# A change to a kernel

A Trainium2 kernel in Tile. Each change is traced through the code before it is run; then its result is given, and at the end why.

## The inputs

From the reference program:

~~~python
D_MODEL = 1024
BATCH = 1
SEQ = 1024
DEPTH = 2
CTX_LEN = 256
GRID_W = 64
N_EVEN = (DEPTH + 1) // 2
N_ODD = DEPTH // 2
NORM_EPS = 1e-6
F32 = jnp.float32
LRU_WIDTH = D_MODEL
LRU_HEADS = 8
LRU_HEAD_DIM = LRU_WIDTH // LRU_HEADS
LRU_CONV = 4
LRU_C = 8.0
S5_WIDTH = D_MODEL // 2
S5_GROUP = 16
S5_GROUPS = S5_WIDTH // S5_GROUP
S5_STATE = 64
S5_DT_MIN = 1e-3
S5_DT_MAX = 1e-1
EVEN_SPLITS = (LRU_WIDTH, 2 * LRU_WIDTH, 2 * LRU_WIDTH + S5_WIDTH)
EVEN_IN = 2 * LRU_WIDTH + 2 * S5_WIDTH
EVEN_MIX = LRU_WIDTH + S5_WIDTH
MLA_HEADS = 8
MLA_Q_RANK = 384
MLA_KV_RANK = 256
MLA_NOPE = 128
MLA_ROPE = 64
MLA_V = 128
MLA_WIDTH = MLA_HEADS * MLA_V
MLA_SPLITS = (MLA_Q_RANK, MLA_Q_RANK + MLA_KV_RANK, MLA_Q_RANK + MLA_KV_RANK + MLA_ROPE)
MLA_IN = MLA_Q_RANK + MLA_KV_RANK + MLA_ROPE + MLA_WIDTH
MLA_SCALE = 1.0 / math.sqrt(MLA_NOPE + MLA_ROPE)
ROPE_AXIS = MLA_ROPE // 2
ROPE_BASE = 10000.0
Q_BLOCK = 128
kernel_name = 'hybrid_rglru_s5_mla_prefix_dit'
~~~

The reference program's inputs, by name, type and shape:

~~~text
x: float32 [1, 1024, 1024]
c: float32 [1, 1024]
ctx: float32 [1, 256, 1024]
c_ctx: float32 [1024]
norm_g: float32 [2, 1024]
mod_w: float32 [2, 1024, 3072]
mod_b: float32 [2, 3072]
ev_w_in: float32 [1, 1024, 3072]
lru_conv_w: float32 [1, 4, 1024]
lru_conv_b: float32 [1, 1024]
lru_wr: float32 [1, 2, 8, 128, 128]
lru_br: float32 [1, 2, 1024]
lru_wi: float32 [1, 2, 8, 128, 128]
lru_bi: float32 [1, 2, 1024]
lru_lam: float32 [1, 2, 1024]
s5_lam_re: float32 [1, 2, 32, 64]
s5_lam_im: float32 [1, 2, 32, 64]
s5_log_dt: float32 [1, 2, 32, 64]
s5_b_re: float32 [1, 2, 32, 64, 16]
s5_b_im: float32 [1, 2, 32, 64, 16]
s5_c_re: float32 [1, 2, 32, 16, 64]
s5_c_im: float32 [1, 2, 32, 16, 64]
s5_d: float32 [1, 32, 16]
s5_glu_w: float32 [1, 512, 512]
s5_glu_b: float32 [1, 512]
ev_w_out: float32 [1, 1536, 1024]
mla_w_in: float32 [1, 1024, 1728]
mla_q_norm: float32 [1, 384]
mla_w_uq: float32 [1, 384, 1536]
mla_kv_norm: float32 [1, 256]
mla_w_ukv: float32 [1, 256, 2048]
mla_w_out: float32 [1, 1024, 1024]
final_g: float32 [1024]
~~~

## The kernel

This version passes the check below. Parts that the changes do not touch are left out, as marked.

~~~python
import math
from contextlib import ExitStack
import numpy as np
import concourse.bass as bass
import concourse.tile as tile
from concourse import mybir
F32 = mybir.dt.float32
F32R = mybir.dt.float32r
AF = mybir.ActivationFunctionType
ALU = mybir.AluOpType
PSUM = bass.MemoryType.PSUM
DRAM = bass.MemoryType.DRAM
NCTX, NLAT, NT = 256, 1024, 1280
BLK = ((0, 256), (256, 512), (768, 512))
SEG = ((0, 256, 1), (256, 1024, 0))
CH, NCH = 8, 160
EXT = NCH + 32
MAGIC = 1.5 * 2.0 ** 23
TWO_PI = float(np.float32(6.283185))
ONE_PI = TWO_PI / 2
INV_2PI = 1.0 / (2.0 * math.pi)
C1 = 6.28125
C2 = float(np.float32(np.round((2 * math.pi - C1) * 2 ** 21) / 2 ** 21))
C3 = 2 * math.pi - C1 - C2
EPS = 1e-6
SCALE = 1.0 / math.sqrt(192.0)
def shape_constants():
    ident = np.eye(128, dtype=np.float32)
# ... lines 29 to 56 left out
ROPE_ORDER = np.concatenate([np.arange(0, 16), np.arange(32, 48), np.arange(16, 32), np.arange(48, 64)])
# ... lines 58 to 61 left out
    def chan(a):
        return a.reshape(*a.shape[:-1], -1, 128)
    def wtiles(w, n=128):
        k, m = w.shape
        return w.reshape(k // 128, 128, m // n, n).transpose(2, 1, 0, 3)
    def states(a):
        return a[0].transpose(0, 2, 1).reshape(128, 32)
# ... lines 69 to 104 left out
class Kernel:
    def __init__(self, ctx, tc, t):
        self.tc, self.nc, self.t = tc, tc.nc, t
        self.const = ctx.enter_context(tc.tile_pool(name="const", bufs=1))
        self.dram = ctx.enter_context(tc.tile_pool(name="dram", bufs=1, space=DRAM))
        self.n = 0
    def pool(self, name, side="left", space=None):
        kw = {"space": space} if space else {"side": side}
        return self.tc.alloc_tile_pool(name=name, bufs=1, **kw)
    def tl(self, pool, shape, tag, bufs, dtype=F32):
        self.n += 1
        return pool.tile(shape, dtype, name=f"{tag}_{self.n}", tag=tag, bufs=bufs)
    def big(self, shape=(128, NT), dtype=F32, name="b"):
        self.n += 1
        return self.slots.tile(list(shape), dtype, name=f"{name}_{self.n}", tag="big", bufs=self.nslots)
    def far(self, shape=(128, NT), dtype=F32, name="f"):
        self.n += 1
        return self.rslots.tile(list(shape), dtype, name=f"{name}_{self.n}", tag="far", bufs=16)
    def bank(self, shape, tag, bufs):
        return self.tl(self.ps, shape, tag, bufs)
    def split(self, raw, pool, tag, bufs, shape):
        nc = self.nc
        self.n += 1
        hi = pool.tile(shape, F32R, name=f"{tag}_hi_{self.n}", tag=tag + "h", bufs=bufs)
        nc.scalar.copy(hi, raw)
        lo = pool.tile(shape, F32R, name=f"{tag}_lo_{self.n}", tag=tag + "l", bufs=bufs)
        nc.vector.tensor_sub(lo, raw, hi.bitcast(F32))
        return hi, lo
    def weights(self, src, k, n=128):
        nc = self.nc
        self.n += 1
        raw = self.wp.tile([128, k, n], F32, name=f"wraw_{self.n}", tag="wraw", bufs=2)
        nc.sync.dma_start(raw, src)
        return self.split(raw, self.wp, "w", 2, [128, k, n])
    def mm3(self, out, w, x, start, stop):
        mm = self.nc.tensor.matmul
        mm(out, w[0], x[0], start=start, stop=False)
        mm(out, w[0], x[1], start=False, stop=False)
        mm(out, w[1], x[0], start=False, stop=stop)
    def load_const(self):
        nc, t = self.nc, self.t
        def ld(name):
            a = self.const.tile(list(t[name].shape), F32, name=f"c_{name}", tag=f"c_{name}")
            nc.sync.dma_start(a, t[name])
            return a
# ... lines 150 to 153 left out
        self.ident = ld("ident")
        self.lru, self.dmask, self.s5d = ld("lru"), ld("dmask"), ld("s5d")
        c = self.const
        self.ones = c.tile([128, 128], F32, name="ones")
        nc.vector.memset(self.ones, 1.0)
        self.eps = c.tile([128, 1], F32, name="eps")
        nc.vector.memset(self.eps, EPS)
        self.half_pi = c.tile([128, 1], F32, name="half_pi")
        nc.vector.memset(self.half_pi, math.pi / 2)
        self.cs = c.tile([128, 8, 32], F32, name="cs")
        nc.vector.memset(self.cs, 0.0)
        nc.scalar.activation(self.cs[:, :, 0:2], self.cT, AF.Silu)
    def modulate(self, parts, out):
        nc, t = self.nc, self.t
        pm = self.bank([128, 512], "s5", 2)
# ... lines 169 to 178 left out
        pt = self.bank([128, 4, 4, 32], "s5", 2)
# ... lines 180 to 186 left out
    def norm_scale(self, mod_sc, layer):
        g = self.gains[:, 8 * layer:8 * layer + 8]
        for i in range(2):
            self.nc.vector.scalar_tensor_tensor(mod_sc[:, i], mod_sc[:, i], 1.0, g, ALU.add, ALU.mult)
    def rstd_from(self, banks, out, n, off=0):
        nc = self.nc
        for ps, s, z in banks:
            nc.scalar.activation(out[:, s:s + z], ps[:, 0:z], AF.Sqrt, bias=self.eps, scale=1.0 / n)
        nc.vector.reciprocal(out, out)
    def s5_setup(self):
        nc, t, c, sp = self.nc, self.t, self.const, self.sp
        tt, ts, stt = nc.vector.tensor_tensor, nc.vector.tensor_scalar, nc.vector.scalar_tensor_tensor
        LR, LI, LD = self.s5p[:, 0], self.s5p[:, 1], self.s5p[:, 2]
        sm = sp.tile([128, 12, 32], F32, name="s5small")
        dt, lr, th, n_, u, den, nr, fr, fi, x1, x2 = (sm[:, i] for i in range(11))
        self.s5_rho = c.tile([128, 32], F32, name="s5rho")
        self.s5_u8 = c.tile([128, 32], F32, name="s5u8")
# ... lines 204 to 212 left out
        NP = 19
        v = sp.tile([128, 32, NP], F32, name="s5v")
        w = sp.tile([128, 32, NP], F32, name="s5w")
# ... lines 216 to 221 left out
        sn = sp.tile([128, 32, NP], F32, name="s5sin")
        hs = sp.tile([128, 32, NP], F32, name="s5half")
        nc.scalar.activation(sn, v, AF.Sin, scale=TWO_PI)
        nc.scalar.activation(hs, v, AF.Sin, scale=ONE_PI)
# ... lines 226 to 247 left out
        bcp = sp.tile([128, 2, 32, 16], F32, name="s5b")
        nc.sync.dma_start(bcp, t["s5bc"][:, 0:2])
        ccp = sp.tile([128, 2, 32, 16], F32, name="s5c")
        nc.sync.dma_start(ccp, t["s5bc"][:, 2:4])
        bb = sp.tile([128, 2, 33, 16], F32, name="s5bb")
        nc.vector.memset(bb[:, :, 32], 0.0)
        tmp = sp.tile([128, 2, 32, 16], F32, name="s5tmp", tag="pad", bufs=2)
# ... lines 255 to 262 left out
        for k in range(2):
            p = sp.tile([128, 32, 32], F32, name=f"s5pad{k}", tag="pad", bufs=2)
# ... lines 265 to 268 left out
        scr = self.dram.tile([16, 128, 5, 2, 128], F32, name="s5scr")
# ... lines 270 to 273 left out
        for ch in range(4):
            g0 = 8 * ch
            gs = slice(g0, g0 + 8)
            for k in range(2):
                V = self.big([128, 8, 8, 16], name="s5V")
# ... lines 279 to 283 left out
                for q in range(2):
# ... lines 285 to 287 left out
                    st = sp.tile([128, 4, 128], F32, name=f"s5st{ch}{k}{q}", tag="st", bufs=2)
# ... lines 289 to 293 left out
            for k in range(2):
                C = self.big([128, 8, 9, 16], name="s5C")
# ... lines 296 to 307 left out
            for q in range(2):
                pk = self.bank([128, 144], "g", 3)
                for g4 in range(4):
                    g = g0 + 4 * q + g4
                    o = pk[32 * g4:32 * g4 + 32]
                    for k in range(2):
                        C = Cs[k][:, 4 * q + g4].rearrange("p m h -> p (m h)")
                        nc.tensor.matmul(o[:, 16:144], pads[k][:, g], C[:, 16:144], start=(k == 0), stop=(k == 1))
                    for k in range(2):
                        both = bb[:, k, g:g + 2].rearrange("p g h -> p (g h)")
                        nc.tensor.matmul(o[:, 0:16], both, Cs[k][:, 4 * q + g4, 0], start=(k == 0), stop=(k == 1))
                Q = 2 * ch + q
                nc.scalar.copy(Kt[:, Q], pk)
                stt(Kt[:, Q, 0:16], self.dmask, self.s5d[:, Q:Q + 1], Kt[:, Q, 0:16], ALU.mult, ALU.add)
        dst = scr[:, :, 4].rearrange("(q b) p g n -> p q b g n", b=2)
# ... lines 323 to 328 left out
    def norm0(self):
        nc, t = self.nc, self.t
        self.sh0 = self.const.tile([128, 2, 8], F32, name="sh0")
        self.sc0 = self.const.tile([128, 2, 8], F32, name="sc0")
# ... lines 333 to 338 left out
        self.norm_scale(self.sc0, 0)
        st = [self.bank([128, z], "g", 3) for _, z in BLK]
        for kt in range(8):
            sq = self.big([128, NT], name="sq")
            nc.scalar.activation(sq, xt[kt], AF.Square)
            for (s, z), p in zip(BLK, st):
                nc.tensor.matmul(p, self.ones, sq[:, s:s + z], start=(kt == 0), stop=(kt == 7))
        rstd = self.big([128, NT], name="rstd0")
        self.rstd_from([(p, s, z) for (s, z), p in zip(BLK, st)], rstd, 1024)
        self.n0 = []
        for kt in range(8):
            x = xt[kt]
            hi = self.far(dtype=F32R, name="n0hi")
            lo = self.far(dtype=F32R, name="n0lo")
            for s, z, i in SEG:
                e = slice(s, s + z)
                nc.vector.scalar_tensor_tensor(x[:, e], x[:, e], self.sc0[:, i, kt:kt + 1], rstd[:, e], ALU.mult, ALU.mult)
                sh = self.sh0[:, i, kt:kt + 1]
                nc.scalar.activation(hi[:, e], x[:, e], AF.Identity, bias=sh)
                nc.vector.scalar_tensor_tensor(lo[:, e], x[:, e], sh, hi.bitcast(F32)[:, e], ALU.add, ALU.subtract)
            self.n0.append((hi, lo))
    def w_in(self, nt, evac, tag="mm"):
        w = self.weights(self.t["w_in"][nt], 8)
        for s, z in BLK:
            p = self.bank([128, z], tag, 3)
            for kt in range(8):
                self.mm3(p, (w[0][:, kt], w[1][:, kt]), tuple(a[:, s:s + z] for a in self.n0[kt]), kt == 0, kt == 7)
            evac(p, s, z)
    def ub(self, i):
        nc = self.nc
        u = self.big([128, CH, NCH], name="uT")
        def evac(p, s, z):
            nc.scalar.copy(u[:, :, s // CH:(s + z) // CH], p.rearrange("p (c j) -> p j c", j=CH))
        self.w_in(16 + i, evac, "mm" if i % 2 == 0 else "g")
        nc.gpsimd.dma_start(self.udr[128 * i:128 * i + 128], u)
    def lru_prep(self):
        nc = self.nc
        lam = self.lru[:, :, 5:7]
        sp = self.const.tile([128, 4, 8, 2], F32, name="lrusp")
        e, s, s2, q = (sp[:, i] for i in range(4))
        tt, ts, stt = nc.vector.tensor_tensor, nc.vector.tensor_scalar, nc.vector.scalar_tensor_tensor
        nc.scalar.activation(e, lam, AF.Abs)
        nc.scalar.activation(e, e, AF.Exp, scale=-1.0)
        ts(s, e, 2.0, None, ALU.add)
        nc.vector.reciprocal(s, s)
        tt(s, s, e, ALU.mult)
        tt(s2, s, s, ALU.mult)
# ... lines 386 to 392 left out
        self.lru_s = self.const.tile([128, 2, 8, 2], F32, name="lrus")
        ts(self.lru_s[:, 0], q, -8.0, None, ALU.mult)
        ts(self.lru_s[:, 1], q, 4.0, None, ALU.mult)
    def head_in(self, h):
# ... lines 397 to 400 left out
        def evac(p, s, z):
            nc.scalar.copy(x[:, s:s + z], p)
            nc.scalar.activation(u[:, s:s + z], p, AF.Identity, bias=cw(4), scale=cw(2))
        self.w_in(h, evac)
        stt = nc.vector.scalar_tensor_tensor
        for s, z, _ in SEG:
# ... lines 407 to 409 left out
        uh = self.big([128, NT], F32R, name="uh")
        nc.scalar.copy(uh, u)
        ul = self.big([128, NT], F32R, name="ul")
        nc.vector.tensor_sub(ul, u, uh.bitcast(F32))
        sg = self.big([128, NT], name="sg")
        def evac_g(p, s, z):
            nc.scalar.activation(sg[:, s:s + z], p, AF.Silu)
        self.w_in(8 + h, evac_g)
        return u, (uh, ul), sg
    def head_mix(self, h, u, us, sg):
        nc = self.nc
        stt, scan = nc.vector.scalar_tensor_tensor, nc.vector.tensor_tensor_scan
        ri = []
        for d in range(2):
            raw = self.tl(self.sp, [128, 2, 128], "gwraw", 3)
            nc.sync.dma_start(raw, self.t["gate_w"][h, :, 2 * d:2 * d + 2])
            gw = self.split(raw, self.sp, "gw", 3, [128, 2, 128])
            r = self.big([128, NT], name="r")
            i = self.big([128, NT], name="i")
            for q, o in ((0, r), (1, i)):
                for s, z in BLK:
                    p = self.bank([128, z], "g", 3)
                    self.mm3(p, (gw[0][:, q], gw[1][:, q]), tuple(a[:, s:s + z] for a in us), True, True)
                    k = 7 + 2 * d + q
                    nc.scalar.activation(o[:, s:s + z], p, AF.Sigmoid, bias=self.lru[:, h, k:k + 1])
            ri.append((r, i))
        ab = []
        for d in range(2):
            r, i = ri[d]
            a = self.big([128, NT], name="a")
            nc.scalar.activation(a, r, AF.Exp, scale=self.lru_s[:, 0, h, d:d + 1])
            nc.scalar.activation(r, r, AF.Tanh, scale=self.lru_s[:, 1, h, d:d + 1])
            ab.append(a)
        for d in range(2):
# ... lines 444 to 460 left out
    def s5_batch(self, b):
        nc, sp = self.nc, self.sp
        tt, ts, scan = nc.vector.tensor_tensor, nc.vector.tensor_scalar, nc.vector.tensor_tensor_scan
        def tl(shape, tag, bufs=1):
            return sp.tile(shape, F32, name=f"{tag}_{b}", tag=tag, bufs=bufs)
        w = tl([128, 5, 2, 128], "s5wt", 2)
        nc.sync.dma_start(w, self.s5scr[b])
        U = tl([128, 2, NCH], "U", 2)
        for g in range(2):
            c0 = (2 * b + g) * 16
            nc.sync.dma_start(U[:, g], self.udr[c0:c0 + 16].rearrange("h j c -> j h c"))
        v = tl([128, 2, NCH], "v")
        cos = tl([128, 2, NCH], "cos")
        sn = tl([128, 2, 2, NCH], "sin")
        gs = slice(2 * b, 2 * b + 2)
        tt(v, self.s5_u8[:, gs].unsqueeze(2).to_broadcast([128, 2, NCH]),
           self.tau.unsqueeze(1).to_broadcast([128, 2, NCH]), ALU.mult)
        ts(cos, v, MAGIC, -MAGIC, ALU.add, ALU.add)
        tt(v, v, cos, ALU.subtract)
        nc.scalar.activation(sn[:, 0], v, AF.Sin, scale=TWO_PI)
        nc.scalar.activation(sn[:, 1], v, AF.Sin, scale=-TWO_PI)
        nc.scalar.activation(cos, v, AF.Abs)
        nc.scalar.activation(cos, cos, AF.Sin, scale=-TWO_PI, bias=self.half_pi)
        rho = tl([128, 2, 2, EXT], "rho")
        for g in range(2):
            nc.scalar.activation(rho[:, :, g], self.mask.unsqueeze(1).to_broadcast([128, 2, EXT]), AF.Copy,
                                 scale=self.s5_rho[:, 2 * b + g:2 * b + g + 1])
        cosb = cos.unsqueeze(1).to_broadcast([128, 2, 2, NCH])
        S = tl([128, 2, 2, NCH], "S")
        for g in range(2):
            p = self.bank([128, 2, NCH], "s5", 2)
            for k in range(2):
                nc.tensor.matmul(p[:, k], w[:, k, g], U[:, g], start=True, stop=True)
            nc.scalar.copy(S[:, :, g], p)
        t2 = tl([128, 2, 2, NCH], "t2")
        G = tl([128, 2, 2, EXT], "G")
        tt(t2, sn, S[:, ::-1], ALU.mult)
        tt(S, S, cosb, ALU.mult)
        tt(G[:, :, :, 0:NCH], S, t2, ALU.add)
        nc.scalar.copy(G[:, :, :, NCH:EXT], G[:, :, :, 0:32])
        H = tl([128, 4 * EXT + 2], "H")
        fl = lambda a: a.rearrange("p k g c -> p (k g c)")
# ... lines 503 to 506 left out
        nc.gpsimd.memset(Hv[64:128, :, :, EXT - 1:EXT], 0.0)
        nc.scalar.copy(Hv[64:128, :, :, 0:32], Hv[64:128, :, :, NCH:EXT])
        Hn = Hv[:, :, :, 0:NCH]
        tt(t2, sn[:, ::-1], Hn[:, ::-1], ALU.mult)
        R = tl([128, 2, 2, NCH], "S")
        tt(R, Hn, cosb, ALU.mult)
        tt(R, R, t2, ALU.add)
        p = self.bank([128, 2, NCH], "s5", 2)
        for g in range(2):
            nc.tensor.matmul(p[:, g], w[:, 4, g], U[:, g], start=True, stop=False)
            nc.tensor.matmul(p[:, g], w[:, 2, g], R[:, 0, g], start=False, stop=False)
            nc.tensor.matmul(p[:, g], w[:, 3, g], R[:, 1, g], start=False, stop=True)
        y = tl([128, 2, NCH], "y")
        nc.scalar.copy(y, p)
        for g in range(2):
            c0 = (2 * b + g) * 16
            nc.gpsimd.dma_start(self.ydr[c0:c0 + 16].rearrange("h j c -> j h c"), y[:, g])
    def s5_gate(self):
        nc = self.nc
        sgb = []
        for i in range(4):
            s_ = self.big([128, CH, NCH], name="sgb")
            def evac(p, s, z, s_=s_):
                nc.scalar.activation(s_[:, :, s // CH:(s + z) // CH], p.rearrange("p (c j) -> p j c", j=CH), AF.Silu)
            self.w_in(20 + i, evac)
            sgb.append(s_)
        return sgb
    def s5_out(self, sgb):
        nc = self.nc
        ys = []
        for i in range(4):
# ... lines 538 to 540 left out
            yh = self.big([128, NT], F32R, name="yh")
            nc.scalar.copy(yh, y)
            yl = self.big([128, NT], F32R, name="yl")
            nc.vector.tensor_sub(yl, y, yh.bitcast(F32))
            ys.append((y, yh, yl))
        for i in range(4):
            w = self.weights(self.t["glu_w"][i], 4)
            g = self.big([128, NT], name="glu")
            for s, z in BLK:
                p = self.bank([128, z], "g", 3)
                for kt in range(4):
                    self.mm3(p, (w[0][:, kt], w[1][:, kt]), (ys[kt][1][:, s:s + z], ys[kt][2][:, s:s + z]), kt == 0, kt == 3)
                nc.scalar.activation(g[:, s:s + z], p, AF.Sigmoid, bias=self.gains[:, 29 + i:30 + i])
            nc.vector.tensor_mul(g, g, ys[i][0])
            m = self.big([128, NT], name="mixb")
            nc.vector.tensor_mul(m.rearrange("p (c j) -> p j c", j=CH), g.rearrange("p (j c) -> p j c", j=CH), sgb[i])
            self.mix[8 + i] = self.split_big(m)
    def split_big(self, m, width=NT, alloc=None):
        nc, alloc = self.nc, alloc or self.big
        hi = alloc([128, width], F32R, name="hi")
        nc.scalar.copy(hi, m)
        lo = alloc([128, width], F32R, name="lo")
        nc.vector.tensor_sub(lo, m, hi.bitcast(F32))
        return hi, lo
    def layer0(self):
        nc, tc = self.nc, self.tc
        self.udr = self.dram.tile([512, CH, NCH], F32, name="udr")
        self.ydr = self.dram.tile([512, CH, NCH], F32, name="ydr")
        self.mixdr = self.dram.tile([8, 128, NT], F32, name="mixdr")
        self.x1dr = self.dram.tile([8, 128, NT], F32, name="x1dr")
        self.slots, self.nslots = self.pool("L"), 11
# ... lines 572 to 579 left out
        for i in range(4):
            self.ub(i)
        prev = None
        for h in range(8):
            cur = self.head_in(h)
            if prev is not None:
                self.head_mix(h - 1, *prev)
            self.s5_batch(2 * h)
            self.s5_batch(2 * h + 1)
            prev = cur
        self.head_mix(7, *prev)
        self.sp.release()
        self.slots.release()
        self.slots, self.nslots = self.pool("B"), 19
# ... lines 594 to 603 left out
        self.gt0, self.sh1, self.sc1, self.gt1 = (k.tile([128, 2, 8], F32, name=n) for n in ("gt0", "sh1", "sc1", "gt1"))
# ... lines 605 to 608 left out
    def out0(self):
# ... lines 610 to 612 left out
        for dt in range(8):
            ws = [self.weights(self.t["w_out"][dt, :, 6 * i:6 * i + 6], 6) for i in range(2)]
            xr = self.big([128, NT], name="xr")
            nc.sync.dma_start(xr, self.t["xT"][dt])
            for (s, z), i in zip(BLK, (1, 0, 0)):
                p = self.bank([128, z], "mm", 3)
                for n, kt in enumerate(order):
                    w = ws[kt // 6]
                    self.mm3(p, (w[0][:, kt % 6], w[1][:, kt % 6]), tuple(a[:, s:s + z] for a in self.mix[kt]), n == 0, n == 11)
                nc.vector.scalar_tensor_tensor(xr[:, s:s + z], p, self.gt0[:, i, dt:dt + 1], xr[:, s:s + z], ALU.mult, ALU.add)
            nc.gpsimd.dma_start(self.x1dr[dt], xr)
# ... lines 624 to 630 left out
        banks = []
        for s, z in BLK:
            p = self.bank([128, z], "g", 3)
            nc.tensor.matmul(p, self.ones, acc[:, s:s + z], start=True, stop=True)
            banks.append((p, s, z))
        self.rstd_from(banks, self.rstd1, 1024)
    def norm1(self):
        nc = self.nc
        self.n1 = []
        for dt in range(8):
            al = self.big if dt < 3 else self.far
            hi = al([128, NT + 2], F32R, name="n1hi")
            lo = al([128, NT + 2], F32R, name="n1lo")
            x = self.big([128, NT + 2], name="n1x")
            nc.sync.dma_start(x[:, 0:256], self.x1dr[dt, :, 0:256])
            nc.sync.dma_start(x[:, 258:], self.x1dr[dt, :, 256:])
            nc.vector.tensor_copy(x[:, 256:258], self.sh1[:, ::-1, dt])
            nc.scalar.copy(hi[:, 256:258], x[:, 256:258])
            nc.vector.tensor_sub(lo[:, 256:258], x[:, 256:258], hi.bitcast(F32)[:, 256:258])
            for s, z, i in ((0, 256, 1), (258, NLAT, 0)):
                e = slice(s, s + z)
                sc = self.sc1[:, i, dt:dt + 1]
                nc.scalar.activation(hi[:, e], x[:, e], AF.Copy, scale=sc)
                nc.vector.scalar_tensor_tensor(lo[:, e], x[:, e], sc, hi.bitcast(F32)[:, e], ALU.mult, ALU.subtract)
            self.n1.append((hi, lo))
    def proj1(self, nt, lat):
        nc = self.nc
        w = self.weights(self.t["mla_in"][nt], 8)
        n = NLAT if lat else NT
        o = self.big([128, n], name="pr")
        bias = self.wp.tile([128, 2], F32, name=f"bias{nt}", tag="bias", bufs=4)
        off = NCTX if lat else 0
        if lat:
            blocks = [(256 + 342 * i, 342) for i in range(3)]
        else:
            blocks = [(0, 258), (258, 512), (770, 512)]
        for s, z in blocks:
            p = self.bank([128, z], "mm", 3)
            for kt in range(8):
                self.mm3(p, (w[0][:, kt], w[1][:, kt]), tuple(a[:, s:s + z] for a in self.n1[kt]), kt == 0, kt == 7)
            if s <= 256 < s + z:
                nc.vector.tensor_copy(bias, p[:, 256 - s:258 - s])
            for a, b in ((s, min(s + z, 256)), (max(s, 258), s + z)):
                if a < b:
                    t0 = a - (2 if a >= 258 else 0)
                    nc.vector.tensor_mul(o[:, t0 - off:t0 - off + b - a], p[:, a - s:b - s], self.rstd1[:, t0:t0 + b - a])
        return o, bias
    def low_rank(self, nts, lat, g0):
        nc = self.nc
        n = NLAT if lat else NT
        segs = ((0, NLAT, 1),) if lat else ((0, NCTX, 0), (NCTX, NLAT, 1))
        blocks = ((0, 512), (512, 512)) if lat else BLK
        os = []
        banks = [self.bank([128, z], "g", 3) for _, z in blocks]
        for m, nt in enumerate(nts):
            o, bias = self.proj1(nt, lat)
            sq = self.big([128, n], name="sq")
            for s, z, i in segs:
                nc.vector.tensor_scalar(o[:, s:s + z], o[:, s:s + z], bias[:, i:i + 1], None, ALU.add)
            nc.scalar.activation(sq, o, AF.Square)
            for (s, z), p in zip(blocks, banks):
                nc.tensor.matmul(p, self.ones, sq[:, s:s + z], start=(m == 0), stop=(m == len(nts) - 1))
            os.append(o)
        r = self.big([128, n], name="rq")
        self.rstd_from([(p, s, z) for (s, z), p in zip(blocks, banks)], r, 128 * len(nts))
        res = []
        for m, o in enumerate(os):
            nc.vector.scalar_tensor_tensor(o, o, self.gains[:, g0 + m:g0 + m + 1], r, ALU.mult, ALU.mult)
            res.append(self.split_big(o, n, self.far if lat else self.big))
        return res
    def rope(self, dst, src, s):
        nc = self.nc
        sw = self.big([128, NLAT], name="sw")
        nc.vector.stream_shuffle(sw, src[:, s:s + NLAT], [(i + 16) % 32 for i in range(32)])
        nc.vector.tensor_mul(sw, sw, self.rope_t[1])
        nc.vector.tensor_mul(dst[:, s:s + NLAT], src[:, s:s + NLAT], self.rope_t[0])
        nc.vector.tensor_add(dst[:, s:s + NLAT], dst[:, s:s + NLAT], sw)
    def layer1(self):
# ... lines 709 to 715 left out
        self.gdr = self.dram.tile([8, 128, NLAT], F32, name="gdr")
        kr, bias = self.proj1(0, False)
        for s, z, i in ((0, NCTX, 0), (NCTX, NLAT, 1)):
            nc.vector.tensor_scalar(kr[:, s:s + z], kr[:, s:s + z], bias[:, i:i + 1], None, ALU.add)
        self.rope(kr, kr, NCTX)
        self.kr = self.split_big(kr)
        self.ckv = self.low_rank((1, 2), False, 27)
        self.cq = self.low_rank((3, 4, 5), True, 24)
        for h in range(8):
            g, bias = self.proj1(6 + h, True)
            nc.scalar.activation(g, g, AF.Silu, bias=bias[:, 1:2])
            nc.gpsimd.dma_start(self.gdr[h], g)
        self.queries()
    def make_q(self, nt):
        w = self.weights(self.t["w_uq"][nt], 3)
        for s in (0, 512):
            p = self.bank([128, 512], "mm", 3)
            for kt in range(3):
                self.mm3(p, (w[0][:, kt], w[1][:, kt]), tuple(a[:, s:s + 512] for a in self.cq[kt]), kt == 0, kt == 2)
            yield slice(s, s + 512), p
    def queries(self):
        nc = self.nc
        self.qdr = self.dram.tile([8, 128, 2, NLAT], F32R, name="qdr")
        self.qrdr = self.dram.tile([8, 128, NLAT], F32R, name="qrdr")
        for pr in range(4):
            q = self.big([128, NLAT], name="qr")
            for e, p in self.make_q(8 + pr):
                nc.scalar.copy(q[:, e], p)
            self.rope(q, q, 0)
            hi, lo = self.split_big(q, NLAT)
            for r in range(2):
                d = self.qrdr[2 * pr + r]
                own, other = slice(64 * r, 64 * r + 64), slice(64 - 64 * r, 128 - 64 * r)
                nc.gpsimd.dma_start(d[own], hi[own])
                nc.gpsimd.dma_start(d[other], lo[own])
            for h in (2 * pr, 2 * pr + 1):
                qh, ql = self.big([128, NLAT], F32R, name="qh"), self.big([128, NLAT], F32R, name="ql")
                for e, p in self.make_q(h):
                    nc.scalar.copy(qh[:, e], p)
                    nc.vector.tensor_sub(ql[:, e], p, qh.bitcast(F32)[:, e])
                nc.gpsimd.dma_start(self.qdr[h, :, 0], qh)
                nc.gpsimd.dma_start(self.qdr[h, :, 1], ql)
    def load_q(self, h):
        nc = self.nc
        q = []
        for i in range(2):
            q.append(self.tl(self.at, [128, NLAT], "q", 4, F32R))
            nc.gpsimd.dma_start(q[i], self.qdr[h, :, i])
        qr = self.tl(self.at, [128, NLAT], "qr", 2, F32R)
        nc.gpsimd.dma_start(qr, self.qrdr[h])
        sg = self.big([128, NLAT], name="sgl")
        nc.sync.dma_start(sg, self.gdr[h])
        return q, qr, sg
    def make_v(self, pr, res):
        nc = self.nc
        w = self.weights(self.t["w_uv"][pr], 2, 256)
        def piece(t):
            p = self.bank([128, 256], "pt", 2)
            for kt in range(2):
                x = tuple(a[:, 128 * t:128 * t + 128] for a in self.ckv[kt])
                self.mm3(p, x, (w[0][:, kt], w[1][:, kt]), kt == 0, kt == 1)
            v = self.tl(self.at, [128, 2, 256], "v", 20, F32R)
            nc.scalar.copy(v[:, 0], p)
            nc.vector.tensor_sub(v[:, 1], p, v.bitcast(F32)[:, 0])
            res[t] = (v[:, 0], v[:, 1])
        return [lambda t=t: piece(t) for t in range(10)]
    def make_k(self, h):
        nc = self.nc
        w = self.weights(self.t["w_uk"][h], 2)
        kh, kl = self.big(dtype=F32R, name="kh"), self.big(dtype=F32R, name="kl")
        def piece(s, z):
            p = self.bank([128, z], "pt", 2)
            for kt in range(2):
                self.mm3(p, (w[0][:, kt], w[1][:, kt]), tuple(a[:, s:s + z] for a in self.ckv[kt]), kt == 0, kt == 1)
            nc.scalar.copy(kh[:, s:s + z], p)
            nc.vector.tensor_sub(kl[:, s:s + z], p, kh.bitcast(F32)[:, s:s + z])
        return (kh, kl), [lambda b=b: piece(*b) for b in BLK]
    def attention(self):
        nc = self.nc
        self.rslots.release()
        self.at = self.pool("at", "right")
        self.odr = self.dram.tile([8, 128, NLAT], F32, name="odr")
        SS = self.tl(self.ps, [128, 2560], "S", 1)
        place = ((0, (256, 512, 0), (768, 512, 512), (0, 256, 1024)), (1280, (256, 512, 256), (768, 512, 768), (0, 256, 0)))
        units = [(h, p) for h in range(8) for p in range(NLAT // 256)]
        st = {}
        mm = nc.tensor.matmul
        def score_part(u, e, n, sm):
            h, p_ = u
            k, q, qr, _, _ = st[h]
            hb = 64 * (h % 2)
            base, *parts = place[e]
            s, z, off = parts[n]
            c0 = 256 * p_ + 128 * e
            qs, ks = slice(c0, c0 + 128), slice(s, s + z)
            d = SS[:, base + off:base + off + z]
            mm(d, q[0][:, qs], k[0][:, ks], start=True, stop=False)
            mm(d, q[0][:, qs], k[1][:, ks], start=False, stop=False)
            mm(d, q[1][:, qs], k[0][:, ks], start=False, stop=False)
            mm(d, qr[:, qs], self.kr[0][:, ks], start=False, stop=False)
            mm(d, qr[hb:hb + 64, qs], self.kr[1][hb:hb + 64, ks], start=False, stop=True)
            nc.vector.reduce_max(sm[:, n:n + 1], d, axis=mybir.AxisListType.X)
        def softmax(e, sm):
            base, *parts = place[e]
            nc.vector.reduce_max(sm[:, 3:4], sm[:, 0:3], axis=mybir.AxisListType.X)
            nc.vector.tensor_scalar(sm[:, 4:5], sm[:, 3:4], -SCALE, None, ALU.mult)
            P = self.big(name="P")
            nc.scalar.activation(P, SS[:, base:base + 1280], AF.Exp, bias=sm[:, 4:5], scale=SCALE, accum_out=sm[:, 5:6])
            nc.vector.reciprocal(sm[:, 6:7], sm[:, 5:6])
            nc.vector.tensor_scalar(P, P, sm[:, 6:7], None, ALU.mult)
            return P, parts
        def flip(sc, t2):
            pt = self.bank([128, 2, 2, 128], "pt", 2)
            for i in range(2):
                for e in range(2):
                    key = 128 * (2 * t2 + i)
                    P, parts = sc[e]
                    off = next(o_ + key - s for s, z, o_ in parts if s <= key < s + z)
                    nc.tensor.transpose(pt[:, i, e], P[:, off:off + 128], self.ident)
            ph = self.tl(self.at, [128, 2, 256], "ph", 3, F32R)
            pl = self.tl(self.at, [128, 2, 256], "pl", 3, F32R)
            ptv = pt.rearrange("p i e q -> p i (e q)")
            nc.scalar.copy(ph, ptv)
            nc.vector.tensor_sub(pl, ptv, ph.bitcast(F32))
            return ph, pl
        def weigh(u, pv, t2, pp, vs):
            h = u[0]
            for i in range(2):
                t = 2 * t2 + i
                vv = tuple(a[:, 128 * (h % 2):128 * (h % 2) + 128] for a in vs[h // 2][t])
                self.mm3(pv, vv, (pp[0][:, i], pp[1][:, i]), t == 0, t == 9)
        def finish(u, pv):
            h, p_ = u
            _, _, _, sg, o = st[h]
            cs = slice(256 * p_, 256 * p_ + 256)
            nc.vector.tensor_mul(o[:, cs], pv, sg[:, cs])
            if p_ == 3:
                nc.gpsimd.dma_start(self.odr[h], o)
        with self.tc.manual_schedule():
            extra = []
            def fill(n=1):
                for _ in range(n):
                    if extra:
                        extra.pop(0)()
            vs = {0: [None] * 10}
            for f in self.make_v(0, vs[0]):
                f()
            st[0] = self.load_q(0)
            kk, fs = self.make_k(0)
            for f in fs:
                f()
            st[0] = (kk, *st[0], self.big([128, NLAT], name="oh"))
            prev = None
            for n in range(len(units) + 1):
                u = units[n] if n < len(units) else None
                if u and u[0] < 7:
                    h = u[0] + 1
                    if u[1] == 0:
                        nq = self.load_q(h)
                        if h % 2 == 0:
                            vs[h // 2] = [None] * 10
                            vfs = self.make_v(h // 2, vs[h // 2])
                    if u[1] == 1:
                        nk, fs = self.make_k(h)
                        extra += fs
                        st[h] = (nk, *nq, self.big([128, NLAT], name="oh"))
                    if h % 2 == 0:
                        extra += vfs[:3]
                        vfs = vfs[3:]
                if u:
                    sm = [self.tl(self.at, [128, 8], "sm", 6) for _ in range(2)]
                    score_part(u, 0, 0, sm[0])
                    score_part(u, 0, 1, sm[0])
                if prev:
                    pu, sc, late = prev
                    if late:
                        late()
                    fill()
                    pv = self.bank([128, 256], "pv", 1)
                    pp = {0: flip(sc, 0)}
                    pp[1] = flip(sc, 1)
                if u:
                    score_part(u, 0, 2, sm[0])
                    P0 = softmax(0, sm[0])
                if prev:
                    weigh(pu, pv, 0, pp[0], vs)
                    pp[2] = flip(sc, 2)
                if u:
                    score_part(u, 1, 0, sm[1])
                if prev:
                    weigh(pu, pv, 1, pp[1], vs)
                    pp[3] = flip(sc, 3)
                fill()
                if u:
                    score_part(u, 1, 1, sm[1])
                if prev:
                    weigh(pu, pv, 2, pp[2], vs)
                    pp[4] = flip(sc, 4)
                if u:
                    score_part(u, 1, 2, sm[1])
                    P1 = softmax(1, sm[1])
                if prev:
                    weigh(pu, pv, 3, pp[3], vs)
                fill()
                if prev:
                    def late_(pu=pu, pv=pv, x=pp[4]):
                        weigh(pu, pv, 4, x, vs)
                        finish(pu, pv)
                    if not u:
                        late_()
                else:
                    late_ = None
                if u:
                    prev = (u, (P0, P1), late_)
        self.at.release()
    def out1(self):
        nc = self.nc
        self.rslots = self.pool("D", "right")
        os = []
        for h in range(8):
            o = self.big([128, NLAT], name="o")
            nc.sync.dma_start(o, self.odr[h])
            os.append(self.split_big(o, NLAT, self.far))
        xs = []
        st = [self.bank([128, 512], "g", 3) for _ in range(2)]
        for dt in range(8):
            w = self.weights(self.t["w_o"][dt], 8)
            x = self.big([128, NLAT], name="x1")
            nc.sync.dma_start(x, self.x1dr[dt, :, NCTX:])
            sq = self.big([128, NLAT], name="sq2")
            for b in range(2):
                s = 512 * b
                p = self.bank([128, 512], "mm", 3)
                for kt in range(8):
                    self.mm3(p, (w[0][:, kt], w[1][:, kt]), tuple(a[:, s:s + 512] for a in os[kt]), kt == 0, kt == 7)
                nc.vector.scalar_tensor_tensor(x[:, s:s + 512], p, self.gt1[:, 0, dt:dt + 1], x[:, s:s + 512], ALU.mult, ALU.add)
                nc.scalar.activation(sq[:, s:s + 512], x[:, s:s + 512], AF.Square)
                nc.tensor.matmul(st[b], self.ones, sq[:, s:s + 512], start=(dt == 0), stop=(dt == 7))
            xs.append(x)
        r = self.big([128, NLAT], name="rf")
        for b in range(2):
            s = 512 * b
            nc.scalar.activation(r[:, s:s + 512], st[b], AF.Sqrt, bias=self.eps, scale=1.0 / 1024)
            nc.vector.reciprocal(r[:, s:s + 512], r[:, s:s + 512])
            for dt in range(8):
                x = xs[dt]
                nc.vector.scalar_tensor_tensor(x[:, s:s + 512], x[:, s:s + 512], self.gains[:, 16 + dt:17 + dt], r[:, s:s + 512], ALU.mult, ALU.mult)
                nc.sync.dma_start(self.t["out"][dt, :, s:s + 512], x[:, s:s + 512])
        self.slots.release()
        self.rslots.release()
        self.wp.release()
def program(tc, t, upto=None):
    with ExitStack() as ctx:
        k = Kernel(ctx, tc, t)
        for phase in ((k.load_const, k.layer0, k.layer1), (k.attention,), (k.out1,)):
            with tc.tile_pool(name="ps", bufs=1, space=PSUM) as k.ps:
                for step in phase:
                    step()
def kernel(**inputs):
    import concourse.bacc as bacc
    from concourse.bass_utils import run_bass_kernel_spmd
    arrays = lay_out(**{k: np.asarray(v) for k, v in inputs.items()})
    nc = bacc.Bacc("TRN2", target_bir_lowering=False, num_devices=1)
    t = {k: nc.dram_tensor(f"in_{k}", a.shape, F32, kind="ExternalInput").ap() for k, a in arrays.items()}
    t["out"] = nc.dram_tensor("out_xT", (8, 128, NLAT), F32, kind="ExternalOutput").ap()
    with tile.TileContext(nc) as tc:
        program(tc, t)
    r = run_bass_kernel_spmd(nc, [{f"in_{k}": a for k, a in arrays.items()}], core_ids=[0])
    return np.ascontiguousarray(r.results[0]["out_xT"].reshape(1024, NLAT).T)[None]
~~~

## The check

Each version is built for the chip and then run in the instruction-level simulator with its race detector on. The run must end, and the outputs must be finite and agree with the reference within bounds. A version can fail by a data race, a semaphore race, a deadlock, NaN or inf, wrong values, a read of memory that it has not written, or a refusal by the build. The simulator fills memory that was never written with NaN and refuses most reads of bytes that still belong to an earlier tile. Tile gives a tile its slot at its first write; tiles of one tag take their slots in the order in which the code first writes them, while other ready work may be reordered; a deadlock over slots is found when the kernel is built.

## Change 1, to the kernel above

~~~diff
--- before.py
+++ after.py
@@ -795,55 +795,68 @@
         self.rslots.release()
         self.at = self.pool("at", "right")
         self.odr = self.dram.tile([8, 128, NLAT], F32, name="odr")
-        SS = self.tl(self.ps, [128, 2560], "S", 1)
-        place = ((0, (256, 512, 0), (768, 512, 512), (0, 256, 1024)), (1280, (256, 512, 256), (768, 512, 768), (0, 256, 0)))
         units = [(h, p) for h in range(8) for p in range(NLAT // 256)]
         st = {}
         mm = nc.tensor.matmul
-        def score_part(u, e, n, sm):
+        def products(u, e, d, s, z):
             h, p_ = u
             k, q, qr, _, _ = st[h]
             hb = 64 * (h % 2)
-            base, *parts = place[e]
-            s, z, off = parts[n]
             c0 = 256 * p_ + 128 * e
             qs, ks = slice(c0, c0 + 128), slice(s, s + z)
-            d = SS[:, base + off:base + off + z]
             mm(d, q[0][:, qs], k[0][:, ks], start=True, stop=False)
             mm(d, q[0][:, qs], k[1][:, ks], start=False, stop=False)
             mm(d, q[1][:, qs], k[0][:, ks], start=False, stop=False)
             mm(d, qr[:, qs], self.kr[0][:, ks], start=False, stop=False)
             mm(d, qr[hb:hb + 64, qs], self.kr[1][hb:hb + 64, ks], start=False, stop=True)
-            nc.vector.reduce_max(sm[:, n:n + 1], d, axis=mybir.AxisListType.X)
-        def softmax(e, sm):
-            base, *parts = place[e]
-            nc.vector.reduce_max(sm[:, 3:4], sm[:, 0:3], axis=mybir.AxisListType.X)
-            nc.vector.tensor_scalar(sm[:, 4:5], sm[:, 3:4], -SCALE, None, ALU.mult)
-            P = self.big(name="P")
-            nc.scalar.activation(P, SS[:, base:base + 1280], AF.Exp, bias=sm[:, 4:5], scale=SCALE, accum_out=sm[:, 5:6])
-            nc.vector.reciprocal(sm[:, 6:7], sm[:, 5:6])
-            nc.vector.tensor_scalar(P, P, sm[:, 6:7], None, ALU.mult)
-            return P, parts
-        def flip(sc, t2):
-            pt = self.bank([128, 2, 2, 128], "pt", 2)
-            for i in range(2):
-                for e in range(2):
-                    key = 128 * (2 * t2 + i)
-                    P, parts = sc[e]
-                    off = next(o_ + key - s for s, z, o_ in parts if s <= key < s + z)
-                    nc.tensor.transpose(pt[:, i, e], P[:, off:off + 128], self.ident)
-            ph = self.tl(self.at, [128, 2, 256], "ph", 3, F32R)
-            pl = self.tl(self.at, [128, 2, 256], "pl", 3, F32R)
-            ptv = pt.rearrange("p i e q -> p i (e q)")
-            nc.scalar.copy(ph, ptv)
-            nc.vector.tensor_sub(pl, ptv, ph.bitcast(F32))
-            return ph, pl
-        def weigh(u, pv, t2, pp, vs):
+        class Rows:
+            def __init__(r, u, e):
+                r.u, r.e = u, e
+                r.sm = self.tl(self.at, [128, 12], "sm", 6)
+                r.S = [None] * 3
+            def lat(r, n):
+                r.S[n] = self.bank([128, 512], "S", 4)
+                products(r.u, r.e, r.S[n], BLK[n][0], 512)
+            def top(r, n):
+                nc.vector.reduce_max(r.sm[:, n:n + 1], r.S[n], axis=mybir.AxisListType.X)
+            def exps(r):
+                sm = r.sm
+                nc.vector.reduce_max(sm[:, 3:4], sm[:, 0:3], axis=mybir.AxisListType.X)
+                nc.vector.tensor_scalar(sm[:, 4:5], sm[:, 3:4], -SCALE, None, ALU.mult)
+                r.P = self.big(name="P")
+                for n, (s, z) in enumerate(BLK):
+                    nc.scalar.activation(r.P[:, s:s + z], r.S[n], AF.Exp, bias=sm[:, 4:5], scale=SCALE,
+                                         accum_out=sm[:, 5 + n:6 + n])
+            def normalise(r):
+                sm = r.sm
+                nc.vector.reduce_sum(sm[:, 8:9], sm[:, 5:8], axis=mybir.AxisListType.X)
+                nc.vector.reciprocal(sm[:, 9:10], sm[:, 8:9])
+                nc.vector.tensor_scalar(r.P, r.P, sm[:, 9:10], None, ALU.mult)
+        def ctx_scores(rows):
+            c = self.bank([128, 2, 256], "Sc", 1)
+            for r in rows:
+                r.S[0] = c[:, r.e]
+                products(r.u, r.e, r.S[0], 0, 256)
+        class Flip:
+            def __init__(f, rows, t2):
+                f.t2 = t2
+                f.pt = self.bank([128, 2, 2, 128], "pt", 2)
+                for i in range(2):
+                    for r in rows:
+                        key = 128 * (2 * t2 + i)
+                        nc.tensor.transpose(f.pt[:, i, r.e], r.P[:, key:key + 128], self.ident)
+                f.ptv = f.pt.rearrange("p i e q -> p i (e q)")
+                f.hi = self.tl(self.at, [128, 2, 256], "ph", 3, F32R)
+                f.lo = self.tl(self.at, [128, 2, 256], "pl", 3, F32R)
+                nc.scalar.copy(f.hi, f.ptv)
+            def rest(f):
+                nc.vector.tensor_sub(f.lo, f.ptv, f.hi.bitcast(F32))
+        def weigh(u, pv, f):
             h = u[0]
             for i in range(2):
-                t = 2 * t2 + i
+                t = 2 * f.t2 + i
                 vv = tuple(a[:, 128 * (h % 2):128 * (h % 2) + 128] for a in vs[h // 2][t])
-                self.mm3(pv, vv, (pp[0][:, i], pp[1][:, i]), t == 0, t == 9)
+                self.mm3(pv, vv, (f.hi[:, i], f.lo[:, i]), f.t2 + i == 0, t == 9)
         def finish(u, pv):
             h, p_ = u
             _, _, _, sg, o = st[h]
@@ -869,64 +882,77 @@
             for n in range(len(units) + 1):
                 u = units[n] if n < len(units) else None
                 if u and u[0] < 7:
-                    h = u[0] + 1
+                    h, nxt = u[0] + 1, u[0] // 2 + 1
                     if u[1] == 0:
                         nq = self.load_q(h)
-                        if h % 2 == 0:
-                            vs[h // 2] = [None] * 10
-                            vfs = self.make_v(h // 2, vs[h // 2])
-                    if u[1] == 1:
                         nk, fs = self.make_k(h)
+                        st[h] = (nk, *nq, self.big([128, NLAT], name="oh"))
+                        if nxt < 4:
+                            if nxt not in vs:
+                                vs[nxt] = [None] * 10
+                                vfs = self.make_v(nxt, vs[nxt])
+                            fs = [x for p2 in zip(vfs[0:3], fs) for x in p2] + vfs[3:5]
+                            vfs = vfs[5:]
                         extra += fs
-                        st[h] = (nk, *nq, self.big([128, NLAT], name="oh"))
-                    if h % 2 == 0:
-                        extra += vfs[:3]
-                        vfs = vfs[3:]
                 if u:
-                    sm = [self.tl(self.at, [128, 8], "sm", 6) for _ in range(2)]
-                    score_part(u, 0, 0, sm[0])
-                    score_part(u, 0, 1, sm[0])
+                    r0, r1 = Rows(u, 0), Rows(u, 1)
+                    r0.lat(1)
+                    r0.lat(2)
+                    r0.top(1)
                 if prev:
-                    pu, sc, late = prev
+                    pu, rows, late = prev
+                    rows[1].normalise()
                     if late:
                         late()
-                    fill()
-                    pv = self.bank([128, 256], "pv", 1)
-                    pp = {0: flip(sc, 0)}
-                    pp[1] = flip(sc, 1)
-                if u:
-                    score_part(u, 0, 2, sm[0])
-                    P0 = softmax(0, sm[0])
-                if prev:
-                    weigh(pu, pv, 0, pp[0], vs)
-                    pp[2] = flip(sc, 2)
-                if u:
-                    score_part(u, 1, 0, sm[1])
-                if prev:
-                    weigh(pu, pv, 1, pp[1], vs)
-                    pp[3] = flip(sc, 3)
                 fill()
                 if u:
-                    score_part(u, 1, 1, sm[1])
+                    r0.top(2)
+                    ctx_scores((r0, r1))
                 if prev:
-                    weigh(pu, pv, 2, pp[2], vs)
-                    pp[4] = flip(sc, 4)
+                    pv = self.bank([128, 256], "pv", 1)
+                    f0 = Flip(rows, 0)
+                    f1 = Flip(rows, 1)
                 if u:
-                    score_part(u, 1, 2, sm[1])
-                    P1 = softmax(1, sm[1])
+                    r0.top(0)
+                    r1.top(0)
+                    r0.exps()
                 if prev:
-                    weigh(pu, pv, 3, pp[3], vs)
+                    f0.rest()
+                    f1.rest()
+                if u:
+                    r1.lat(1)
+                if prev:
+                    weigh(pu, pv, f0)
+                    f2 = Flip(rows, 2)
+                if u:
+                    r1.top(1)
+                if prev:
+                    f2.rest()
+                if u:
+                    r1.lat(2)
+                if prev:
+                    weigh(pu, pv, f1)
+                    f3 = Flip(rows, 3)
+                if u:
+                    r0.normalise()
+                    r1.top(2)
+                    r1.exps()
                 fill()
                 if prev:
-                    def late_(pu=pu, pv=pv, x=pp[4]):
-                        weigh(pu, pv, 4, x, vs)
+                    f3.rest()
+                    weigh(pu, pv, f2)
+                    f4 = Flip(rows, 4)
+                    f4.rest()
+                    weigh(pu, pv, f3)
+                    def late_(pu=pu, pv=pv, x=f4):
+                        weigh(pu, pv, x)
                         finish(pu, pv)
                     if not u:
                         late_()
                 else:
                     late_ = None
                 if u:
-                    prev = (u, (P0, P1), late_)
+                    prev = (u, (r0, r1), late_)
         self.at.release()
     def out1(self):
         nc = self.nc
~~~

### Trace

1. Hunks in order.
 - The `SS` tile [128, 2560] and `place` go. Scores now use tag "S" (4 × [128, 512]) and "Sc" (1 × [128, 2, 256]) in PSUM.
 - `score_part` becomes `products` with an explicit destination. `softmax` becomes `Rows` (`lat`, `top`, `exps`, `normalise`, `sm` widened to 12 columns), with P in key order and three `accum_out` columns.
 - `flip` becomes `Flip` plus `rest`; tags "pt" 2, "ph" 3, "pl" 3. `weigh` takes a `Flip`, with start flag `f.t2 + i == 0`.
 - In the loop, `make_k` moves from `u[1] == 0/1` to 0. `make_v` starts at `nxt = u[0] // 2 + 1`, in halves of five. `fill()` calls drop from three to two per trip. Tag "v" stays at 20.

2. PSUM space: S takes 4 banks, Sc 512 × 4 B = 2 KiB = 1 bank, pt 2, pv 1, which is 8 of 8. Each destination stays within one 2 KiB bank, and the `make_k` and `make_v` pieces still use "pt". It fits.

3. Does Sc's sharing of one bank by two accumulation groups lose a partial sum? `ctx_scores` runs `products` for r0 through `stop=True`, then for r1. The Trainium skill says that a first matmul clears the bank's written-bits and not its data, and that matmuls complete in program order. Row 0 is complete before row 1's `start=True`, so its data stays.

4. Values. `f.t2 + i == 0` holds only for t2=0, i=0; `t == 9` closes at t2=4, i=1. P is written at `r.P[:, s:s + z]` for all of BLK, 0..1280, so `P[:, key:key + 128]` is key order and matches `vs[..][t]`. `sm[:, 5:8]` gets three sums, column 8 the total, column 9 its reciprocal; columns 0, 1 and 2 are filled by `top` before `exps`. Row 1 is normalised at the next trip, ahead of its flips. The arithmetic agrees.

5. Slots of S, Sc and pv. The next unit's r0.lat(1) and lat(2) reuse banks whose last reader is r0.exps of the trip before; r1's are read by r1.exps, also earlier. Sc's last reader is r1.exps of the previous trip, ahead of `ctx_scores`. `late()` finishes the old pv before `pv = self.bank(...)`. In each case the earlier tile's readers are written first.

6. Slots of ph, pl and pt. f3.hi needs f0's slot and comes after `weigh(pu, pv, f0)`; f4 needs f1's, after its weigh. Next trip f0 takes f2's, f1 takes f3's, and f2 takes f4's after `late()`. The lo tiles are first written in the same order. For pt, f0 and f1 hold both slots and their `rest` calls precede f2. The second `fill()` comes with f3 unrested but f2 rested, so one slot is free.

7. Are extras done before use? At n=0 (head 0, p=0), h=1, nxt=1: the list is v0,k0,v1,k1,v2,k2,v3,v4, eight items, and `vfs` keeps five. Two pops per trip over n=0..3 make eight, so it empties at the end of n=3. At n=4, h=2, nxt=1: v5,k0,v6,k1,v7,k2,v8,v9, eight items, empty at the end of n=7. K of head h is ready before its first unit, and `vs[1]` is full before head 2. At head 6 nxt=4, so only three K pieces remain. No value is read early.

8. Weight slots (tag "w", 2): v0 and k0 first, then k1 and v1 at n=0. At n=4, k2 takes k1's slot, finished at n=3, while v1's weights stay for v5..v9. At n=8, k3 takes k2's, finished at n=6, and v2 takes v1's, finished at n=7. That holds. Query slots ("q" 4, "qr" 2): head 2 loads at n=4, after head 0's last scores at n=3. The "big" count in this phase is not totalled here.

9. Does tag "v" have room under the earlier `make_v`? `vs[0]` takes 10 slots before the loop. By step 7, `vs[1]` takes the other 10 during n=0..7, so all 20 are taken. `vs[1]` serves heads 2 and 3 and cannot be given up.
 At n=8, u=(2,0): h=3, nxt=2, `vs[2]` is new, and `extra` begins with its v0. The first `fill()` of trip 8 pops it. Its first write, `nc.scalar.copy(v[:, 0], p)`, needs the slot of `vs[0][0]`.

10. Who still reads `vs[0][0]`? prev at n=8 is unit (1,3), and `vs[h // 2]` for h=1 is `vs[0]`. Its `weigh(pu, pv, f0)` reads tiles 0 and 1, but is written after that fill; tiles 8 and 9 are read by `late()` at n=9. `late()` at n=8 belongs to unit (1,2) and frees nothing. So the slot's release depends on a matmul later in the order.

11. Could the copy simply wait? It stands on ScalarE ahead of the f0 copy `nc.scalar.copy(f.hi, f.ptv)`. The Trainium skill says ScalarE's queue is strict FIFO. `weigh(pu, pv, f0)` needs f.hi, f.hi needs ScalarE past the v copy, and the v copy needs `weigh(pu, pv, f0)`. That is a cycle. Reordering by the scheduler could break it, but the loop is under `self.tc.manual_schedule()`, whose name and hand interleaving point to the written order being kept; no printed line defines it.

12. Comparison with the old loop: for vs[2] it called `make_v` at u=(3,0), n=12, after `vs[0]`'s last read at n=9, so 20 slots sufficed. The new loop starts a whole head earlier, at n=8, with the count unchanged. The cycle would recur at n=16 for vs[3] against vs[1].

13. Weighing: PSUM layout, accumulation, softmax and the other slot rotations hold. The v slot cycle at n=8 follows from printed counts and needs only that the written order be kept. The forecast is a deadlock, likely found when the kernel is built. The remaining doubt is `manual_schedule` allowing the v copy to be moved later.

Verdict before the run: it deadlocks (chance of passing: 8 in 100).

### Result

The version deadlocked.

~~~text
DeadlockException: Deadlock detected!
Tile v_1186_9472 (needed by I-9473, InstTensorCopy from kernel.py::778) is waiting for a slot of tag 'v' of pool 'at' (bufs=20); all of that tag's slots are held by v_1024_8644, v_1044_8745, v_1062_8819, v_1090_8977, v_1118_9134, v_1146_9291, v_1166_9392, v_909_8068, v_911_8078, v_913_8088, v_915_8098, v_917_8108, v_919_8118, v_921_8128, v_923_8138, v_925_8148, v_927_8158, v_956_8250, v_968_8330, v_996_8487.
Tile pt_1192_9496 (needed by I-9497, InstMatmult from kernel.py::847) is waiting for a slot of tag 'pt' of pool 'ps' (bufs=2); all of that tag's slots are held by pt_1185_9465, pt_1189_9488.
If the tiles on a line above must be live at the same time, raise bufs= for their tag or give some of them another tag.
  line 1007, in kernel: with tile.TileContext(nc) as tc:
~~~

## Trying a fix

Steps 9 to 11 found this fault. `v_1186_9472` is the first piece of `vs[2]`, blocked by `v_909_8068` to `v_927_8158` of `vs[0]` and ten tiles of `vs[1]`. The `pt` line follows from it: `pt_1185_9465` feeds that copy, `pt_1189_9488` is `f0`, and `pt_1192_9496` is `f1`.

~~~diff
--- before.py
+++ after.py
@@ -892,5 +892,5 @@
                                 vs[nxt] = [None] * 10
                                 vfs = self.make_v(nxt, vs[nxt])
-                            fs = [x for p2 in zip(vfs[0:3], fs) for x in p2] + vfs[3:5]
+                            fs = [x for p2 in zip(fs, vfs[0:3]) for x in p2] + vfs[3:5]
                             vfs = vfs[5:]
                         extra += fs
~~~

At n=8 and n=16 the first `fill()` now pops a K piece. The V piece comes at the second, after `weigh(pu, pv, f0)` has released tiles 0 and 1. Later V pieces follow `late()`, which releases the last two. Lists still hold eight pieces and empty in four trips. K takes its "big" slots one fill sooner, but the peak at the second fill is unchanged and trips 4 to 7 already met it. A later hidden fault is the remaining risk. Chance of passing: 87 in 100.

The patched version passed the check.

The run confirms that the build now gets past trips 8 and 16 and that the outputs agree; the patched version was not run on a chip. The patch cures the fault. It gives up one fill of head start for the first three V pieces of each list that holds V pieces, and keeps the early `make_v` and the 20 slots. More `bufs` for `v` would be another place, if SBUF has room. The run settles the doubt over `big` for this version.

## Why change 1 failed

The rule comes from the message and the code: a slot is freed only after its last reader, so on queues that keep the written order a write that takes it deadlocks when that reader can run only after the write, or after work that stands behind the write or waits for something the write holds up. Here `weigh(pu, pv, f0)` needs `f.hi`, whose copy stands behind the V copy on ScalarE. Before the change `make_v` for `vs[2]` was first called at n=12, after the `late()` of n=9, the last reader of `vs[0]`. That distance protected the 20 slots.

On a chip. The build stops while the instructions are being ordered, so no program exists and nothing reaches a chip.

The trace in hindsight. Steps 9 and 10 decided it: 20 slots taken, a 21st wanted at trip 8, and `vs[0][0]` read only later in that trip.

Step 1 is false in a detail: "`make_k` moves from `u[1] == 0/1` to 0"; it stood under `u[1] == 1` only.

Step 6 checks `pt` at the second `fill()` and misses the first, whose bank the message shows held. Step 11 reached the cycle by ScalarE alone and took from its name that `manual_schedule` keeps the written order; the result fits that. Step 8 is off by one trip in saying that head 1's K weights are finished at n=3: by step 7's list the third K piece is popped at n=2, which changes nothing. Step 8 left the `big` count open; the failing run did not settle it, and the patched version shows only that the slots suffice.

The recurrence at n=16 in step 12 was not run with the V piece first; in the patched version that trip begins with a K piece and passes.

To carry over. When a change starts a producer's next round earlier under a fixed slot count, find the trip where the first tile beyond the count is written. Check, for it and the tiles after it, that the last reader of the slot taken stands before that write in the written order. If it does not, check that the reader depends neither on the write nor on anything that the waiting write holds up.
